# A change to a kernel

A Trainium2 kernel in raw Bass. Each change is traced through the code before it is run; then its result is given, and at the end why.

## The inputs

From the reference program:

~~~python
D_MODEL = 1024
BATCH = 1
SEQ = 1024
DEPTH = 1
PLE_DIM = 256
ATTN_HEADS = 8
ATTN_KV_HEADS = 2
ATTN_HEAD_DIM = 64
ATTN_GROUPS = ATTN_HEADS // ATTN_KV_HEADS
WINDOW = 128
ATTN_BLOCK = 128
ROPE_THETA = 10000.0
DN_HEADS = 4
DN_HEAD_DIM = 128
DN_CONV = 4
DN_CHUNK = 64
D_FF = 4 * D_MODEL
EPS = 1e-6
ATTN_Q = ATTN_HEADS * ATTN_HEAD_DIM
ATTN_KV = ATTN_KV_HEADS * ATTN_HEAD_DIM
DN_W = DN_HEADS * DN_HEAD_DIM
MIX_WIDTH = ATTN_Q + DN_W
SPLIT_SIZES = (ATTN_Q, ATTN_KV, ATTN_KV, DN_W, DN_W, DN_W, DN_W, DN_HEADS, DN_HEADS)
D_IN = sum(SPLIT_SIZES)
CONV_CH = 3 * DN_W
CHUNK = 64
N_META = 16
Q_BLOCK = 128
CONV_W = 256
CONV_K = 3
MLA_HEADS = 8
QK_NOPE = 64
QK_ROPE = 32
QK_HEAD = QK_NOPE + QK_ROPE
V_HEAD = 64
MLA_W = MLA_HEADS * V_HEAD
Q_RANK = 256
KV_RANK = 128
RET_HEADS = 4
RET_HEAD = 64
RET_W = RET_HEADS * RET_HEAD
D_MIX = CONV_W + MLA_W + RET_W
IN_SPLITS = (CONV_W, CONV_W, CONV_W, CONV_W, Q_RANK, KV_RANK, QK_ROPE, MLA_W, RET_W, RET_W, RET_W, RET_W)
def setup_inputs(seed=0):
    out = dict(first_inputs(seed))
    for name, value in second_inputs(seed + 1).items():
        if name != "x":
            out[name + "_2"] = value
    return out
def setup_inputs(seed=0):
    import zlib
    import numpy as np
    out = dict(_drawn_inputs(seed))
    spreads = {}
    factors = {'norm_mix': 3.377,
     'dn_norm': 5.652,
     'sinks': 8.0,
     'norm_mlp': 2.946,
     'norm_ple': 173.474,
     'conv_b_2': 33.397,
     'q_a_norm_2': 8.0,
     'kv_a_norm_2': 8.0,
     'q_norm_2': 8.0,
     'k_norm_2': 8.0,
     'ret_norm_2': 14.861}
    for name, (base, spread) in spreads.items():
        noise = np.random.default_rng([zlib.crc32(name.encode()), seed]).standard_normal(out[name].shape)
        drawn = base * np.exp(spread * noise) if base else spread * noise
        out[name] = __import__('jax').numpy.asarray(drawn.astype(out[name].dtype))
    for name, factor in factors.items():
        out[name] = (out[name] * factor).astype(out[name].dtype)
    return out
~~~

## The kernel

This version passes the check below. Parts that the changes do not touch are left out, as marked.

~~~python
from contextlib import ExitStack
import numpy as np
import concourse.bass as bass
from concourse import mybir
F32 = mybir.dt.float32
F32R = mybir.dt.float32r
ALU = mybir.AluOpType
ACT = mybir.ActivationFunctionType
AX = mybir.AxisListType
EPS = 1e-6
T = 1024
NB = 8
NMETA = 16
T2 = T + NMETA
BIG = 1e30
class Queues:
# ... lines 17 to 23 left out
    def mark(self, name):
        pass
# ... lines 26 to 29 left out
        after, self.held[eng] = list(after) + self.held[eng], []
# ... lines 31 to 36 left out
    def op(self, eng, fn, after=(), signal=True):
        waits = self._waits(eng, after)
        if signal:
            self.count[eng] += 1
        self.lists[eng].append((fn, waits, (self.sems[eng], 1) if signal else None))
        return (eng, self.count[eng])
    def dma(self, name, out, in_, after=()):
# ... lines 44 to 62 left out
        self.aps, self.use, self.n = aps, [[] for _ in aps], 0
# ... lines 64 to 67 left out
def layout_vec():
    cols, at = {}, 0
    for name, n in (("g_mix", 8), ("g_mlp", 8), ("g_ple", 8), ("g_fin", 8), ("g_ln2", 8), ("conv", 48),
                    ("conv2", 6), ("convb2", 2), ("gqa", 2), ("gkv", 1), ("dnn", 128), ("sinks", 8),
# ... lines 72 to 82 left out
def layout_c2():
    cols, at = {}, 0
    for name, n in (("rmask", 512), ("g128", 2), ("m64", 256), ("kvd", 4), ("qd", 4), ("mkvd", 4), ("cosr", 9 * 32), ("sinr", 9 * 32),
# ... lines 86 to 89 left out
def build(nc, ap, ctx):
    Q = Queues(nc, ctx)
    op = Q.op
    base = 16512
    def at(name, off, shape, dt=F32):
        return nc.alloc_sbuf_tensor_at(name, [128] + list(shape), dt, offset=base + off)
# ... lines 96 to 114 left out
    eps = fixed("eps", [4])
    ba = fixed("ba", [NB, 8])
    sm = {n: fixed(n, [32]) for n in ("beta", "gdec", "gcum", "eg", "nbeg", "dlast", "kdsc", "ssk", "rk", "sso", "sp1", "sp2")}
    ssq, rq_ = sm["sp1"], sm["sp2"]
# ... lines 119 to 132 left out
    def X(name, off, shape, dt=F32):
# ... lines 134 to 143 left out
    ps = ctx.enter_context(nc.psum_tensor("ps", [128, 8 * 512], F32))
    banks = [Bank(ps[:, 512 * i:512 * i + 512]) for i in range(8)]
    def bc(a, shape):
        return a.to_broadcast(shape)
# ... lines 148 to 151 left out
    t_eps = op("pool", lambda e: e.memset(eps[:, 0:1], EPS))
    t_eps = op("pool", lambda e: e.memset(eps[:, 1:2], 128 * EPS))
    t_eps = op("pool", lambda e: e.memset(eps[:, 2:3], 1.0))
# ... lines 155 to 159 left out
    def wload(i):
        if i < len(panels) and i not in wtok["loaded"]:
            src, nk, ncol = panels[i]
            dst = raw[i % 2][:, 0:nk * ncol].rearrange("p (k n) -> p k n", k=nk)
            after = wtok["split"].get(i - 2, [])
            wtok["loaded"][i] = Q.dma(f"d_w{i % 2}", dst, src, after)
# ... lines 166 to 183 left out
    def mm3(out, i, tile, ncol, xh, xl, first, last, after):
# ... lines 185 to 188 left out
        return op("pe", lambda e: e.matmul(out, l, xh, start=False, stop=last), signal=last)
    dense_turn = [0]
    def dense_bank():
        b = banks[dense_turn[0] % 4]
        dense_turn[0] += 1
        return b
# ... lines 195 to 200 stand in the diff
        for c0, c1_ in cols:
            b = dense_bank()
            for k in range(nk):
# ... lines 204 to 209 stand in the diff
    def transposes(bank, pairs, after):
        after = list(after) + list(bank.free)
        t = None
        for n, (o_, i_) in enumerate(pairs):
            p = i_.shape[0]
            t = op("pe", lambda e, o_=o_, i_=i_, p=p: e.transpose(o_, i_, ident[0:p, 0:p]),
                   after if n == 0 else [], signal=(n == len(pairs) - 1))
        return t
# ... lines 218 to 222 left out
    def stats(acc, after, dst, n, scale, bias):
        out = []
        for c0 in range(0, n, 512):
# ... lines 226 to 229 left out
            t = op("act", lambda e, b=b, c0=c0, c1_=c1_: e.activation(dst[:, c0:c1_], b.ap[:, 0:c1_ - c0], ACT.Sqrt,
                                                                     scale=scale, bias=bias), [t, t_eps])
            b.free = [t]
            out.append(op("dve", lambda e, c0=c0, c1_=c1_: e.reciprocal(dst[:, c0:c1_], dst[:, c0:c1_]), [t]))
        return out
    w_in_order = [("ba", 2696)] + [("dk", 1280 + 128 * j) for j in range(4)] + \
        [("dq", 768 + 128 * j) for j in range(4)] + [("dv", 1792 + 128 * j) for j in range(4)] + \
# ... lines 237 to 252 left out
        if g + 1 < NG:
            up_panels(g + 1)
        down_panels(g)
# ... lines 256 to 262 stand in the diff
    for j in range(8):
        wpanel("w_out_2", 0, 8, 128 * j, 128)
    xt = M("xt", 0, [NB, T])
# ... lines 266 to 271 left out
    for k in range(8):
        for hf in range(2):
# ... lines 274 to 279 left out
            a = op("act", lambda e, b=b, dh=dh, g=g: e.activation(dh, b.ap, ACT.Copy, scale=g), [t, t_vec])
# ... lines 281 to 287 left out
            else:
                p = op("pool", lambda e, s=s, acc=acc: e.tensor_tensor(acc, acc, s[:], ALU.add), [q, t_acc[hf]])
# ... lines 290 to 293 left out
    t_rst = stats(sqacc, list(t_acc), RST, T, 1.0 / T, eps[:, 0:1])
    Q.mark("start")
# ... lines 296 to 304 left out
    accs = Ring([M("fm0", 56, [T]), M("fm1", 60, [T])])
    t_pad = op("pool", lambda e: e.memset(fmc[:, 0:3], 0.0), t_acc)
    fmc_use = [t_pad]
    def evac_scaled(dst):
        toks = []
        def f(ps, c, t, use=()):
            d, r = dst[:, c[0]:c[1]], RST[:, c[0]:c[1]]
            k = op("dve", lambda e: e.tensor_tensor(d, ps, r, ALU.mult), [t, t_rst[c[0] // 512]] + list(use))
            toks.append(k)
            return k
        return f, toks
    def to_tokens(src, after, evac):
        t = None
        for hf in range(2):
            b = misc_bank()
# ... lines 320 to 325 stand in the diff
        f, toks = evac_scaled(fm)
        dense(x1, lambda ps, c, t: f(ps, c, t, use))
        def ev(ps, b0, t):
# ... lines 329 to 335 stand in the diff
    gt = {}
    def do_gates():
        bb, aa = ba[:, :, 0:4], ba[:, :, 4:8]
        s1, s2 = sm["sp1"], sm["sp2"]
        gt["beta"] = op("act", lambda e: e.activation(v84(beta), bb, ACT.Sigmoid), t_ba)
        t1 = op("dve", lambda e: e.tensor_tensor(aa, aa, bc(V("dtb").unsqueeze(1), [128, NB, 4]), ALU.add), t_ba + [t_vec])
        t2 = op("dve", lambda e: e.scalar_tensor_tensor(v84(s1), aa, -1.0, aa, ALU.mult, ALU.max), [t1])
        t2 = op("act", lambda e: e.activation(s1[:], s1[:], ACT.Exp, scale=-1.0), [t2])
        t2 = op("act", lambda e: e.activation(s1[:], s1[:], ACT.Ln, bias=eps[:, 2:3]), [t2, t_eps])
        t3 = op("dve", lambda e: e.scalar_tensor_tensor(v84(s2), aa, 0.0, v84(s1), ALU.max, ALU.add), [t1, t2])
        t4 = op("act", lambda e: e.activation(eps[:, 3:4], eps[:, 2:3], ACT.Copy), [t_eps])
        na = op("act", lambda e: e.activation(s1[:, 0:4], V("alog"), ACT.Exp), [t3, t_vec])
        t5 = op("dve", lambda e: e.scalar_tensor_tensor(v84(gdec), v84(s2), -1.0, bc(s1[:, 0:4].unsqueeze(1), [128, NB, 4]),
                                                        ALU.mult, ALU.mult), [t3, na, t4])
        b = misc_bank()
        op("pe", lambda e: e.matmul(b.ap[:, 0:32], C1("tri"), gdec[:], start=True, stop=True), [t5, t_c1] + b.free, signal=False)
        t6 = op("pe", lambda e: e.matmul(b.ap[:, 32:64], ones[:], gdec[:], start=True, stop=True), [t_ones])
        x_ = op("act", lambda e: e.activation(dlast[:], b.ap[:, 32:64], ACT.Exp), [t6])
        c = op("dve", lambda e: e.tensor_copy(gcum[:], b.ap[:, 0:32]), [t6, x_])
        d = op("dve", lambda e: e.tensor_tensor(kdsc[:], b.ap[:, 32:64], gcum[:], ALU.subtract), [c])
        y = op("act", lambda e: e.activation(eg[:], gcum[:], ACT.Exp), [c])
        gt["kdsc"] = op("act", lambda e: e.activation(kdsc[:], kdsc[:], ACT.Exp), [d])
        gt["nbeg"] = op("dve", lambda e: e.scalar_tensor_tensor(nbeg[:], beta[:], -1.0, eg[:], ALU.mult, ALU.mult), [y, gt["beta"]])
        gt["gcum"], gt["dlast"], gt["eg"] = c, x_, y
        b.free = [d, x_]
    t_tm = {"k": [], "q": [], "v": []}
    def do_conv(kind, j):
        i, fm, use = accs.take()
# ... lines 364 to 369 stand in the diff
        for tap in range(1, 4):
            t = op("dve", lambda e, tap=tap: e.scalar_tensor_tensor(fm[:], fmc[:, tap:T + tap], w[:, tap:tap + 1], fm[:], ALU.mult, ALU.add), [t])
        fmc_use[:] = [t]
        t = op("act", lambda e: e.activation(fm[:], fm[:], ACT.Silu), [t])
        dst = {"q": tqh, "k": tkh, "v": tv}[kind]
        got = []
        def ev(ps, b0, t):
            d = dst[:, b0:b0 + 4, j, :]
            if kind == "v":
                bb = bc(v84(beta)[:, b0:b0 + 4, j].unsqueeze(2), [128, 4, 128])
                k = op("dve", lambda e: e.tensor_tensor(d, ps, bb, ALU.mult), [t, gt["beta"], t_rst[0]])
            else:
# ... lines 382 to 400 stand in the diff
        dst = tkh if kind == "k" else tqh
        t = op("act", lambda e: e.activation(r[:], ss[:], ACT.Sqrt, scale=sc, bias=bi), t_tm[kind] + [t_eps, gt["nbeg"]])
        t = op("dve", lambda e: e.reciprocal(r[:], r[:]), [t])
        out = []
        for b in range(NB):
            d = dst[:, b, :, :]
            s_ = bc(r[:, 4 * b:4 * b + 4].unsqueeze(2), [128, 4, 128])
            out.append(op("pool", lambda e, d=d, s_=s_: e.tensor_tensor(d, d, s_, ALU.mult), [t]))
        t_tm[kind] = out
    t_aq, t_ak, t_av, t_tz = [], [], [], [None] * NB
    def do_plain(kind, j):
# ... lines 412 to 417 stand in the diff
                ks = []
                for u in range(2):
                    h = 2 * j + u
                    s_ = (h % 4) * 2 + h // 4
                    d = tq[:, b0:b0 + 4, 64 * s_:64 * s_ + 64]
                    k = op("act", lambda e, d=d, u=u: e.activation(d, p2[:, :, u, :], ACT.Copy), [t])
                t_aq.append(k)
            elif kind == "dz":
                d = tz[:, b0:b0 + 4, 128 * j:128 * j + 128]
                k = op("act", lambda e: e.activation(d, ps, ACT.Silu), [t])
                w = bc(V("dnn").unsqueeze(1), [128, 4, 128])
                for b in range(4):
                    t_tz[b0 + b] = op("pool", lambda e: e.tensor_tensor(d, d, w, ALU.mult), [k, t_vec]) if b == 0 else t_tz[b0]
            else:
                d = (tk if kind == "ak" else tav)[:, b0:b0 + 4, :]
# ... lines 433 to 439 stand in the diff
        n = view.shape[0]
        cb, sb_ = bc(cos.unsqueeze(1), [n, nh, half]), bc(sin.unsqueeze(1), [n, nh, half])
        w = [x[0:n, 0:nh * half].rearrange("p (h d) -> p h d", h=nh) for x in tmp]
        t1 = op(eng, lambda e: e.tensor_tensor(w[0], a, cb, ALU.mult), after)
        t2 = op(eng, lambda e: e.tensor_tensor(w[1], b, sb_, ALU.mult), after)
        t3 = op(eng, lambda e: e.tensor_tensor(w[2], b, cb, ALU.mult), after)
        t4 = op(eng, lambda e: e.tensor_tensor(w[3], a, sb_, ALU.mult), after)
        t5 = op(eng, lambda e: e.tensor_tensor(a, w[0], w[1], ALU.subtract), [t2, t4])
        return op(eng, lambda e: e.tensor_tensor(b, w[2], w[3], ALU.add), [t4, t5])
    for n_, (kind, c0) in enumerate(w_in_order):
# ... lines 450 to 464 stand in the diff
    sinv = C1("sin").rearrange("p (b d) -> p b d", b=NB)
    t_q, t_k = [], []
    for b in range(NB):
        first = t_aq + t_ak + fmc_use + [t_c1]
        t_q.append(rope(tq[:, b, :].rearrange("p (h d) -> p h d", h=8), 8, 32, cosv[:, b, :], sinv[:, b, :], "dve", rt,
                        first + t_q[-1:] + t_k[-1:]))
        t_k.append(rope(tk[:, b, :].rearrange("p (h d) -> p h d", h=2), 2, 32, cosv[:, b, :], sinv[:, b, :], "dve", rt,
# ... lines 472 to 475 left out
    def XS(name, shape):
# ... lines 477 to 479 left out
        h = X(name, xo[0], shape)
# ... lines 481 to 497 left out
    def attn_block(i, tkT):
# ... lines 499 to 505 left out
        si, s_, suse = sc.take()
# ... lines 507 to 509 left out
        yield
        for half in range(2):
# ... lines 512 to 520 left out
            for kv in range(2):
                b = banks[2 * half + kv]
                for u in range(2):
                    sl = 2 * (2 * half + u) + kv
                    k = op("dve", lambda e, b=b, u=u, sl=sl: e.tensor_tensor_reduce(
                        s_[:, sl, 0:n], b.ap[:, 256 * u:256 * u + n], C1("am")[:, 256 - n:256], 0.125,
                        V("sinks")[:, sl:sl + 1], ALU.add, ALU.max, mm[:, sl:sl + 1]), [ts[kv], t_c1, t_vec] + suse)
                    tmax.append(k)
                b.free = [k]
            yield
        k1 = op("dve", lambda e: e.tensor_scalar(ng, mm, -1.0, None, ALU.mult), tmax)
        k2 = op("dve", lambda e: e.tensor_tensor(sk, V("sinks"), mm, ALU.subtract), tmax)
        te = [op("act", lambda e: e.activation(sk, sk, ACT.Exp), [k2])]
        for sl in range(8):
            te.append(op("act", lambda e, sl=sl: e.activation(s_[:, sl, 0:n], s_[:, sl, 0:n], ACT.Exp, bias=ng[:, sl:sl + 1],
                                                              accum_out=dn[:, sl:sl + 1]), [k1]))
        k3 = op("dve", lambda e: e.tensor_tensor(dn, dn, sk, ALU.add), te)
        k3 = op("dve", lambda e: e.reciprocal(rc, dn), [k3])
        pi, p_, puse = pT.take()
        yield
        tp = []
        for c in range(4):
            b = banks[c]
            prs = [(b.ap[:, 256 * u + 128 * x:256 * u + 128 * x + 128], s_[:, 2 * c + u, 128 * x:128 * x + 128])
# ... lines 545 to 555 left out
        sc.use[si] = [t]
        yield
# ... lines 558 to 565 left out
        pT.use[pi] = [t]
        qTb.use[qi] = [t]
        dst = tq[:, i, :].rearrange("p (u g d) -> p g u d", u=2, g=4)
        src = b.ap.rearrange("p (g u d) -> p g u d", u=2, g=4)
        for u in range(2):
            rcb = bc(rc.rearrange("p (g u) -> p g u", u=2)[:, :, u].unsqueeze(2), [128, 4, 64])
            k = op("dve", lambda e, u=u, rcb=rcb: e.tensor_tensor(dst[:, :, u, :], src[:, :, u, :], rcb, ALU.mult), [t, k3])
        b.free = [k]
        t_attn[i] = k
        yield
    def attention():
# ... lines 577 to 583 left out
        yield
        for i in range(NB):
            yield from attn_block(i, tkT)
    prep_out = {}
    def prep(i):
        g4 = gcum[:, 4 * i:4 * i + 4]
# ... lines 590 to 594 left out
        t = transposes(b4, [(b4.ap[:, 128 * h:128 * h + 128], tkh[:, i, h, :]) for h in range(4)], t_tm["k"])
        tkt = op("act", lambda e: e.activation(k_[:], h4(b4), ACT.Copy), [t] + kuse)
        tkd = op("pool", lambda e: e.tensor_tensor(tkh[:, i, :, :], tkh[:, i, :, :], bc(kdsc[:, 4 * i:4 * i + 4].unsqueeze(2), [128, 4, 128]), ALU.mult),
                 [t, gt["kdsc"]])
        b4.free = [tkt]
        t = transposes(b5, [(b5.ap[:, 128 * h:128 * h + 128], tqh[:, i, h, :]) for h in range(4)], t_tm["q"])
# ... lines 601 to 603 left out
        yield
        id4 = bc(ident[:].unsqueeze(1), [128, 4, 128])
        t = op("dve", lambda e: e.tensor_tensor(dg[:], id4, bc(g4.unsqueeze(2), [128, 4, 128]), ALU.mult), [gt["gcum"], t_id] + prep_out.get("dg", []))
        tg = op("pe", lambda e: e.matmul(b4.ap, ones[:], dg[:].rearrange("p h s -> p (h s)"), start=True, stop=True), [t] + b4.free)
        prep_out["dg"] = [tg]
        for h in range(4):
            k1 = op("dve", lambda e, h=h: e.scalar_tensor_tensor(dd[:, h, :], h4(b4)[:, h, :], g4[:, h:h + 1], C1("ms"), ALU.subtract, ALU.add), [tg])
# ... lines 611 to 632 left out
        tt = op("dve", lambda e: e.tensor_tensor(Tm[:], Tm[:], id4, ALU.add), [k])
# ... lines 634 to 636 left out
        for lv in range(6):
# ... lines 638 to 640 left out
            for h in range(4):
                ev = Tm[:, h, :].rearrange("p (c u w) -> p c u w", u=2, w=w)[:, :, 0, :]
# ... lines 643 to 650 left out
            tt = op("dve", lambda e, even=even, w=w: e.tensor_tensor(even, even, b5.ap[:, 0:256].rearrange("p (c w) -> p c w", w=w), ALU.subtract), [t])
# ... lines 652 to 660 left out
    def scan(i):
# ... lines 662 to 712 left out
        sq = tkh[:, i, :, :]
# ... lines 714 to 747 left out
    def split_tokens(groups, ncols=T):
        toks = {}
        for k, c0, pairs, after in groups:
# ... lines 751 to 777 left out
        i, s, use = ring.take()
# ... lines 779 to 785 left out
        ring.use[i] = [p]
# ... lines 787 to 790 left out
    for n in range(8):
# ... lines 792 to 800 left out
        def ev(ps, c, t, n=n, txr=txr):
# ... lines 802 to 809 left out
    def norm_split(g, ntok, off=0):
        toks = {}
# ... lines 812 to 834 left out
    def up(g):
        for f in range(G):
            def ev(ps, c, t, f=f):
# ... lines 838 to 849 left out
    def down(g):
        for j in range(4):
            i = next_panel()
            for u in range(2):
                n = 2 * j + u
                def ev(ps, c, t, n=n):
# ... lines 856 to 895 left out
    for n in range(8):
        got = {}
        def ev_g(ps, c, t, got=got):
# ... lines 899 to 903 left out
        def ev_p(ps, c, t, got=got, n=n):
# ... lines 905 to 914 left out
        for c0 in (0, 512):
# ... lines 916 to 918 left out
            q = op("act", lambda e, s=s, src=src, gf=gf: e.activation(s[:], src, ACT.Square, scale=gf), use)
# ... lines 920 to 922 left out
            else:
                p = op("pool", lambda e, s=s, a2=a2: e.tensor_tensor(a2, a2, s[:], ALU.add), [q] + tacc2[c0])
            tacc2[c0] = [p]
            sqn.use[i] = [p]
    Q.mark("ple")
# ... lines 928 to 931 left out
    mt_ = M("meta", 60, [T])
    t_m = Q.dma("d_m", mt_[0:NMETA, :], ap["meta"], [("pool", Q.count["pool"])] + ple_done)
# ... lines 934 to 938 left out
    t_r1 = stats(acc1, tacc[0] + tacc[512], R1, T, 1.0 / T, eps[:, 0:1])
    t_rst = []
    for hf in range(2):
# ... lines 942 to 947 left out
        k = op("act", lambda e, s=s: e.activation(RST[:, s], RST[:, s], ACT.Sqrt, scale=1.0 / T, bias=eps[:, 0:1]), [k])
        k = op("dve", lambda e, s=s: e.reciprocal(RST[:, s], RST[:, s]), [k])
# ... lines 950 to 953 left out
    k = op("act", lambda e: e.activation(ms[0:NMETA, 1:2], ms[0:NMETA, 0:1], ACT.Sqrt, scale=1.0 / T, bias=eps[0:NMETA, 0:1]), [k])
    k = op("dve", lambda e: e.reciprocal(ms[0:NMETA, 1:2], ms[0:NMETA, 1:2]), [k])
# ... lines 956 to 958 left out
    g3 = bc(V("g_ln2").unsqueeze(2), [128, 8, 16])
# ... lines 960 to 976 left out
    ro = M("ro", 40, [NB, 256])
    rk = M("rk", 48, [NB + 1, 256])
    rv = M("rv", 57, [NB + 1, 256])
    trz = M("trz", 66, [NB, 256])
    fms = Ring([M(f"f2_{i}", 74 + 4.125 * i, [T2 + 2]) for i in range(3)])
    cnv = M("cnv", 86.5, [T2 + 2])
    u2 = lambda k, c0: utok[(k, 0 if c0 < NMETA else (NMETA if c0 < 512 + NMETA else 512 + NMETA))]
    def scaled(dst, off, got, use=()):
        def f(ps, c, t):
            d = dst[:, c[0] + off:c[1] + off]
            if c[0] < NMETA:
                k = op("dve", lambda e: e.tensor_copy(d, ps), [t] + list(use))
            else:
                r = RST[:, c[0] - NMETA:c[1] - NMETA]
                k = op("dve", lambda e: e.tensor_tensor(d, ps, r, ALU.mult), [t, t_rst[(c[0] - NMETA) // 512]] + list(use))
            got.append(k)
            return k
# ... lines 994 to 996 left out
    def conv2(j):
        w = V("conv2")[:, 3 * j:3 * j + 3]
        ix, fx, use = fms.take()
        gx = []
        dense(u2, scaled(fx, 2, gx, use), cols=REAL2 + META2)
        ic, fc, use = fms.take()
        z = op("pool", lambda e: e.memset(fc[:, 0:2], 0.0), use)
        gc = []
        dense(u2, scaled(fc, 2, gc, use), cols=REAL2 + META2)
        k = op("pool", lambda e: e.tensor_tensor(fc[:, 2:T2 + 2], fc[:, 2:T2 + 2], fx[:, 2:T2 + 2], ALU.mult), gx + gc)
        fms.use[ix] = [k]
        y = cnv[:, 0:T]
        k = op("dve", lambda e: e.tensor_scalar(y, fc[:, NMETA:NMETA + T], w[:, 0:1], V("convb2")[:, j:j + 1], ALU.mult, ALU.add), [k, z, t_vec] + cnv_use)
        for tap in (1, 2):
            k = op("dve", lambda e, tap=tap: e.scalar_tensor_tensor(y, fc[:, NMETA + tap:NMETA + tap + T], w[:, tap:tap + 1], y, ALU.mult, ALU.add), [k])
        fms.use[ic] = [k]
        ib, fb, use = fms.take()
        gb = []
        dense(u2, scaled(fb, 2, gb, use), cols=REAL2)
        k = op("pool", lambda e: e.tensor_tensor(y, y, fb[:, NMETA + 2:T2 + 2], ALU.mult), gb + [k])
        fms.use[ib] = [k]
        iz, fz, use = fms.take()
        gz = []
        dense(u2, scaled(fz, 2, gz, use), cols=REAL2)
        a = op("act", lambda e: e.activation(fz[:, NMETA + 2:T2 + 2], fz[:, NMETA + 2:T2 + 2], ACT.Silu), gz)
        k = op("pool", lambda e: e.tensor_tensor(yc[:, j, :], y, fz[:, NMETA + 2:T2 + 2], ALU.mult), [k, a])
        fms.use[iz] = [k]
        cnv_use[:] = [k]
        t_yc.append(k)
    def to_tokens2(fm, after, evac, meta):
        for hf in range(2):
            b = misc_bank()
            t = transposes(b, [(b.ap[:, 128 * j:128 * j + 128], fm[:, NMETA + 512 * hf + 128 * j:NMETA + 512 * hf + 128 * j + 128]) for j in range(4)], after)
            b.free = [evac(b.ap.rearrange("p (b f) -> p b f", b=4), 4 * hf, 4, 128, t)]
        if meta:
            b = misc_bank()
            t = transposes(b, [(b.ap[0:NMETA, 0:128], fm[:, 0:NMETA])], after)
            b.free = [evac(b.ap[:, 0:128].rearrange("p (b f) -> p b f", b=1), NB, 1, NMETA, t)]
        return t
    def tokens_of(dst, lo, hi, d0, meta, func=None, gate=None):
        got = []
        def ev(ps, b0, nb, rows, t):
            d = dst[0:rows, b0:b0 + nb, d0:d0 + hi - lo]
            k = op("act", lambda e: e.activation(d, ps[0:rows, :, lo:hi], func or ACT.Copy), [t])
            got.append(k)
            if gate is not None:
                got.append(op("pool", lambda e: e.tensor_tensor(d.rearrange("p b (h d) -> p b h d", d=64), d.rearrange("p b (h d) -> p b h d", d=64), gate, ALU.mult), [k, t_vec]))
            return k
        return ev, got
    def panel_tokens(outs, meta):
        i, fm, use = fms.take()
        g = []
        dense(u2, scaled(fm, 0, g, use), cols=REAL2 + (META2 if meta else ()))
        def ev(ps, b0, nb, rows, t):
            k = None
# ... lines 1052 to 1069 stand in the diff
        dense(u2, scaled(fm, 0, g, use), cols=REAL2)
        def ev(ps, b0, nb, rows, t, j=j):
            d = trz[:, b0:b0 + nb, 128 * j:128 * j + 128]
            k = op("act", lambda e: e.activation(d, ps, ACT.Silu), [t])
            for h in range(2):
# ... lines 1075 to 1081 stand in the diff
    rt2 = [M(f"rt2_{i}", 91 + 0.5 * i, [128]) for i in range(4)]
    kdt = M("kdt", 93, [256])
    rqT = [M(f"rqT{i}", 94 + i, [2, 128]) for i in range(1)]
    rkT = [M(f"rkT{i}", 95 + i, [2, 128]) for i in range(1)]
    rS = M("rS", 96, [4, 128])
    rC = M("rC", 98, [256])
# ... lines 1088 to 1100 stand in the diff
        kd3 = kdt[0:rows].rearrange("p (h d) -> p h d", h=4)
        k = op("pool", lambda e: e.tensor_tensor(kd3, src_k, dec, ALU.mult), after + st_free["kdt"])
        b = misc_bank()
        for h in range(4):
            t = op("pe", lambda e, h=h: e.matmul(b.ap[64 * (h % 2):64 * (h % 2) + 64, 64 * (h // 2):64 * (h // 2) + 64],
                                                 kdt[0:rows, 64 * h:64 * h + 64], rv[0:rows, vb, 64 * h:64 * h + 64], start=True, stop=True),
                   [k] + t_rv + b.free, signal=(h == 3))
        st_free["kdt"] = [t]
        pv = b.ap[:, 0:128].rearrange("p (u e) -> p u e", u=2)
        if first:
            k = op("dve", lambda e: e.tensor_copy(rR[:], pv), [t])
        else:
            for u in range(2):
                k = op("dve", lambda e, u=u: e.scalar_tensor_tensor(rR[:, u, :], rR[:, u, :], C2("g128")[:, u:u + 1], pv[:, u, :], ALU.mult, ALU.add),
                       [t] + st_free["R"])
# ... lines 1116 to 1132 stand in the diff
        r2 = rS[:].rearrange("p (c u) s -> p u c s", u=2)
        for u in range(2):
            for c in range(2):
                t = op("pe", lambda e, u=u, c=c: e.matmul(b2[u].ap[:, 128 * c:128 * c + 128], k_[64 * u:64 * u + 64, c, :], q_[64 * u:64 * u + 64, c, :],
                                                          start=True, stop=True), [a1, a2] + b2[u].free, signal=(c == 1))
# ... lines 1138 to 1143 stand in the diff
            for c in range(2):
                t = op("pe", lambda e, u=u, c=c: e.matmul(b3[u].ap[:, 64 * c:64 * c + 64], q_[64 * u:64 * u + 64, c, :], rR[64 * u:64 * u + 64, c, :],
                                                          start=True, stop=True), [a1, state] + b3[u].free, signal=(c == 1))
            st_free["R"] = [t]
            qd = bc(C2("qd").rearrange("p (c u) -> p u c", u=2)[:, u, :].unsqueeze(2), [128, 2, 64])
            dc = rC[:].rearrange("p (c u e) -> p u c e", u=2, e=64)[:, u, :, :]
            kc.append(op("dve", lambda e, u=u, dc=dc, qd=qd: e.tensor_tensor(dc, b3[u].ap[:, 0:128].rearrange("p (c e) -> p c e", c=2), qd, ALU.mult),
# ... lines 1151 to 1156 stand in the diff
                   ks + t_rv + bo.free, signal=(h == 3))
        st_free["S"] = [t]
        k = op("dve", lambda e: e.tensor_tensor(ro[:, i, :], bo.ap[:, 0:256], rC[:], ALU.add), [t] + kc)
        st_free["C"] = [k]
        bo.free = [k]
        p = op("pool", lambda e: e.tensor_tensor(rso[:], ro[:, i, :], ro[:, i, :], ALU.mult), [k] + st_free["o"])
# ... lines 1163 to 1179 stand in the diff
        Q.hold(e_, ret_done)
    tmz = M("tmz", 48, [NB, 512])
    kr = M("kr", 96, [NB + 1, 32])
    fms = Ring([M(f"f3_{i}", 76.25 + 4.125 * i, [T2 + 2]) for i in range(2)])
    t_kr, t_mz = [], []
    ev_kr, got = tokens_of(kr, 0, 32, 0, True)
    ev_m, got2 = tokens_of(tmz, 32, 128, 0, False, ACT.Silu)
    def ev_mz(ps, b0, nb, rows, t):
        return ev_m(ps, b0, nb, rows, t) if rows == 128 else ev_kr_last[0]
    ev_kr_last = [None]
    def ev_krx(ps, b0, nb, rows, t):
# ... lines 1191 to 1205 stand in the diff
    mst = M("mst", 97.25, [72])
    mq, mkv = mst[:, 0:8], mst[:, 8:17]
    tsq = []
# ... lines 1209 to 1218 left out
    k = op("act", lambda e, b=b: e.activation(mq, b.ap[:, 0:8], ACT.Sqrt, scale=1.0 / 256, bias=eps[:, 0:1]), [t])
    k = op("act", lambda e, b=b: e.activation(mkv[:, 0:8], b.ap[:, 8:16], ACT.Sqrt, scale=1.0 / 128, bias=eps[:, 0:1]), [t])
    k = op("act", lambda e, b=b: e.activation(mkv[0:NMETA, 8:9], b.ap[0:NMETA, 16:17], ACT.Sqrt, scale=1.0 / 128, bias=eps[0:NMETA, 0:1]), [t])
    b.free = [k]
    k = op("dve", lambda e: e.reciprocal(mst[:, 0:16], mst[:, 0:16]), [k])
    t_lat = op("dve", lambda e: e.reciprocal(mst[0:NMETA, 16:17], mst[0:NMETA, 16:17]), [k])
# ... lines 1225 to 1227 left out
    cqH, cqL = X("cqH", 0, [2, T], F32R), X("cqL", 8 * KA, [2, T], F32R)
    uqH, uqL = X("uqH", 16 * KA, [2, 768], F32R), X("uqL", 22 * KA, [2, 768], F32R)
    ckH, ckL = X("ckH", 51712, [T2], F32R), X("ckL", 51712 + 4160, [T2], F32R)
    ukH = X("ukH", 51712 + 8320, [1024], F32R)
    ukL = M("ukL", 97.75, [1024], F32R)
    uqr = X("uqr", 28 * KA, [2, 768])
    ukr = X("ukr", 34 * KA, [1024])
    d_uq = Q.dma("d_uq", uqr[:], ap["w_uq"].rearrange("(k p) n -> p k n", p=128), x_free)
    d_uk = Q.dma("d_uk", ukr[:], ap["w_ukv"], x_free)
    def split_to(dh, dl, src, g, after):
# ... lines 1238 to 1240 left out
        a = op("act", lambda e: e.activation(dh, src, ACT.Copy, scale=g), after)
# ... lines 1242 to 1257 left out
    for i in range(NB):
# ... lines 1259 to 1275 left out
        k = op("dve", lambda e, s3=s3, st8=st8: e.tensor_reduce(st8, s3, AX.X, ALU.add), [p])
        sq_use[i % 2] = [k]
        k = op("dve", lambda e, st8=st8: e.tensor_scalar(st8, st8, 96 * EPS, None, ALU.add), [k])
        k = op("act", lambda e, st8=st8: e.activation(st8, st8, ACT.Sqrt), [k])
        k = op("dve", lambda e, st8=st8: e.reciprocal(st8, st8), [k])
        k = op("dve", lambda e, q3=q3, st8=st8: e.tensor_tensor(q3, q3, bc(st8.unsqueeze(2), [128, 8, 96]), ALU.mult), [k, p])
        p = op("pool", lambda e, q3=q3: e.tensor_tensor(q3, q3, bc(V("qn").unsqueeze(1), [128, 8, 96]), ALU.mult), [k, t_vec])
        t_qm.append(rope(q3[:, :, 64:96], 8, 16, cosm[:, i, :], sinm[:, i, :], "dve", rt3, [p] + t_qm[-1:]))
    uq_done = pe_now()
    Q.mark("uq")
    kTm = X("kTm", 0, [8, T2])
    vm = X("vm", 33280, [NB + 1, 512])
# ... lines 1288 to 1293 left out
    for rows, bsl in ((128, slice(0, NB)), (NMETA, slice(NB, NB + 1))):
        nb = bsl.stop - bsl.start
        src, dst = kr[0:rows, bsl, :], krs[0:rows, bsl, :]
        p = op("pool", lambda e, src=src, dst=dst: e.tensor_tensor(dst, src, src, ALU.mult), t_kr)
        k = op("dve", lambda e, dst=dst, rows=rows, bsl=bsl: e.tensor_reduce(kr2[0:rows, bsl], dst, AX.X, ALU.add), [p])
        g = bc(V("kn")[0:rows, 64:96].unsqueeze(1), [rows, nb, 32])
# ... lines 1300 to 1303 left out
    for bb in range(NB + 1):
        rows = 128 if bb < NB else NMETA
        t_krr.append(rope(kr[0:rows, bb:bb + 1, :], 1, 16, cosm[0:rows, bb, :], sinm[0:rows, bb, :], "dve", rk4, t1 + t_krr[-1:]))
    t_kT, t_v = [], []
    kt_use = [[], []]
    ksq, ksq_use = X("ksq", 51712 + 12416, [512]), []
    for bb in range(NB + 1):
# ... lines 1311 to 1314 left out
        for u in range(2):
# ... lines 1316 to 1325 left out
            dv = vm[0:rows, bb, 256 * u:256 * u + 256].rearrange("p (h d) -> p h d", h=4)
            a = op("act", lambda e, dv=dv, p4=p4, r=r: e.activation(dv, p4[:, :, 1, :], ACT.Copy, scale=r), [t, t_lat])
            dk = kt[0:rows, 4 * u:4 * u + 4, 0:64]
            k = op("dve", lambda e, dk=dk, p4=p4, r=r: e.tensor_scalar(dk, p4[:, :, 0, :], r, None, ALU.mult), [t, a] + kt_use[bb % 2])
# ... lines 1330 to 1332 left out
        ss = mst[0:rows, 56 + 8 * (bb % 2):64 + 8 * (bb % 2)]
        sqd = ksq[0:rows].rearrange("p (h d) -> p h d", h=8)
        p = op("pool", lambda e, kn=kn, sqd=sqd: e.tensor_tensor(sqd, kn, kn, ALU.mult), [k] + ksq_use)
        k = op("dve", lambda e, ss=ss, sqd=sqd: e.tensor_reduce(ss, sqd, AX.X, ALU.add), [p])
        ksq_use[:] = [k]
        k = op("dve", lambda e, ss=ss, bb=bb, rows=rows: e.tensor_scalar(ss, ss, kr2[0:rows, bb:bb + 1], None, ALU.add), [k])
        k = op("act", lambda e, ss=ss, rows=rows: e.activation(ss, ss, ACT.Sqrt, scale=1.0 / 96, bias=eps[0:rows, 0:1]), [k])
        k = op("dve", lambda e, ss=ss: e.reciprocal(ss, ss), [k])
        krb = bc(kr[0:rows, bb:bb + 1, :], [rows, 8, 32])
        k1 = op("dve", lambda e, kt=kt, rows=rows, ss=ss, krb=krb: e.tensor_tensor(kt[0:rows, :, 64:96], krb, bc(ss.unsqueeze(2), [rows, 8, 32]), ALU.mult),
                [k, t_krr[bb]] + kt_use[bb % 2])
        k2 = op("dve", lambda e, kn=kn, ss=ss, rows=rows: e.tensor_tensor(kn, kn, bc(ss.unsqueeze(2), [rows, 8, 64]), ALU.mult), [k])
        p2 = op("pool", lambda e, kn=kn, rows=rows: e.tensor_tensor(kn, kn, bc(V("kn")[0:rows, 0:64].unsqueeze(1), [rows, 8, 64]), ALU.mult), [k2])
# ... lines 1346 to 1382 left out
    def scores(j):
# ... lines 1384 to 1389 left out
        for x in range(0, n, 512):
            c1_ = min(n, x + 512)
            last = c1_ == n
# ... lines 1393 to 1402 left out
        s_ = sP[j % 2]
# ... lines 1404 to 1407 left out
    def turn_p(j):
        i, h = units[j]
        a, n, rg, s_ = info[j]
# ... lines 1411 to 1417 left out
        k1 = op("act", lambda e: e.activation(p_[0:NMETA, 8, :], rg[0:NMETA, 128 * (i + 1):128 * (i + 2)], ACT.Copy), [t] + pP_use[j % 2])
# ... lines 1419 to 1424 left out
    def values(j):
        i, h = units[j]
        k1, k, p_ = info[j]
# ... lines 1428 to 1477 left out
    for n in range(8):
        got = []
        def ev(ps_, c, t, n=n, got=got):
# ... lines 1481 to 1494 left out
    Q.end = [ot_use[i][0] for i in range(3)]
# ... lines 1496 to 1578 left out
        Q = build(nc, ap, ctx)
# ... lines 1580 to 1607 left out
~~~

## The check

Each version is built for the chip and then run in the instruction-level simulator with its race detector on. The run must end, and the outputs must be finite and agree with the reference within bounds. A version can fail by a data race, a semaphore race, a deadlock, NaN or inf, wrong values, a read of memory that it has not written, or a refusal by the build. The simulator fills memory that was never written with NaN and refuses most reads of bytes that still belong to an earlier tile.

## Change 1, to the kernel above

~~~diff
--- before.py
+++ after.py
@@ -195,6 +195,16 @@
     ALL = ((0, 512), (512, 1024))
     REAL2 = ((NMETA, 512 + NMETA), (512 + NMETA, T2))
     META2 = ((0, NMETA),)
+    filler = []
+    def fill():
+        if filler:
+            try:
+                next(filler[0])
+            except StopIteration:
+                filler.pop(0)
+    def drain():
+        while filler:
+            fill()
     def dense(xtok, evac, nk=8, cols=ALL, x=None, panel=None, tile=0, step=128):
         i = next_panel() if panel is None else panel
         xh, xl = x or (XH, XL)
@@ -204,6 +214,8 @@
                 after = wtok["split"][i] + list(b.free) + xtok(k, c0) if k == 0 else xtok(k, c0)
                 t = mm3(b.ap[:, 0:c1_ - c0], i, tile + step * k, 128, xh[:, k, c0:c1_], xl[:, k, c0:c1_],
                         k == 0, k == nk - 1, after)
+                if k % 2:
+                    fill()
             wtok["used"][i] = t
             b.free = [evac(b.ap[:, 0:c1_ - c0], (c0, c1_), t)]
         return t
@@ -256,7 +268,7 @@
     for j in range(8):
         wpanel("w_ple_gate", 0, 8, 128 * j, 128)
         wpanel("w_ple_proj", 0, 2, 128 * j, 128)
-    IN2 = [0, 512, 256, 768, 128, 640, 384, 896] + [1952 + 128 * j for j in range(8)] + \
+    IN2 = [1952 + 128 * j for j in range(8)] + [0, 512, 256, 768, 128, 640, 384, 896] + \
         [1408 + 128 * j for j in range(4)] + [1824] + [1024, 1152, 1280]
     for c0 in IN2:
         wpanel("w_in_2", 0, 8, c0, 128)
@@ -320,6 +332,11 @@
             t = transposes(b, [(b.ap[:, 128 * j:128 * j + 128], src[:, 512 * hf + 128 * j:512 * hf + 128 * j + 128]) for j in range(4)], after)
             b.free = [evac(b.ap.rearrange("p (b f) -> p b f", b=4), 4 * hf, t)]
         return t
+    later = []
+    def flush():
+        todo, later[:] = list(later), []
+        for f in todo:
+            f()
     t_ba = []
     def do_ba():
         i, fm, use = accs.take()
@@ -329,7 +346,9 @@
             k = op("dve", lambda e: e.tensor_copy(ba[:, b0:b0 + 4, :], ps[:, :, 120:128]), [t])
             t_ba.append(k)
             return k
-        accs.use[i] = [to_tokens(fm, toks, ev)]
+        def turn():
+            accs.use[i] = [to_tokens(fm, toks, ev)]
+        later.append(turn)
     beta, gdec, gcum, eg, nbeg, dlast, kdsc = (sm[n] for n in ("beta", "gdec", "gcum", "eg", "nbeg", "dlast", "kdsc"))
     def v84(a):
         return a[:].rearrange("p (b h) -> p b h", b=NB)
@@ -364,6 +383,9 @@
         nonlocal_use = list(fmc_use)
         f, toks = evac_scaled(fmc[:, 3:T + 3])
         dense(x1, lambda ps, c, t: f(ps, c, t, nonlocal_use))
+        flush()
+        if kind == "k" and j == 0:
+            do_gates()
         ch = {"q": 0, "k": 4, "v": 8}[kind] + j
         w = V("conv")[:, 4 * ch:4 * ch + 4]
         t = op("dve", lambda e: e.tensor_scalar(fm[:], fmc[:, 0:T], w[:, 0:1], None, ALU.mult), toks + use + [t_pad, t_vec])
@@ -382,19 +404,24 @@
                 k = op("act", lambda e: e.activation(d, ps, ACT.Copy), [t])
             got.append(k)
             return k
-        tt = to_tokens(fm, [t], ev)
-        if kind == "v":
-            accs.use[i] = [tt]
-            t_tm["v"] += got
-            return
-        full = dst[:, :, j, :]
-        sq = fm[:].rearrange("p (b f) -> p b f", b=NB)
-        ss = sm["ssk"] if kind == "k" else ssq
-        s_ = v84(ss)[:, :, j]
-        t = op("pool", lambda e: e.tensor_tensor(sq, full, full, ALU.mult), got + [tt])
-        t = op("dve", lambda e: e.tensor_reduce(s_, sq, AX.X, ALU.add), [t, gt["gcum"]])
-        accs.use[i] = [t]
-        t_tm[kind] += [t]
+        silu = t
+        def turn():
+            tt = to_tokens(fm, [silu], ev)
+            if kind == "v":
+                accs.use[i] = [tt]
+                t_tm["v"] += got
+                return
+            full = dst[:, :, j, :]
+            sq = fm[:].rearrange("p (b f) -> p b f", b=NB)
+            ss = sm["ssk"] if kind == "k" else ssq
+            s_ = v84(ss)[:, :, j]
+            t = op("pool", lambda e: e.tensor_tensor(sq, full, full, ALU.mult), got + [tt])
+            t = op("dve", lambda e: e.tensor_reduce(s_, sq, AX.X, ALU.add), [t, gt["gcum"]])
+            accs.use[i] = [t]
+            t_tm[kind] += [t]
+            if j == 3:
+                do_l2(kind)
+        later.append(turn)
     def do_l2(kind):
         ss, r = (sm["ssk"], sm["rk"]) if kind == "k" else (ssq, rq_)
         sc, bi = (1.0, eps[:, 0:1]) if kind == "k" else (128.0, eps[:, 1:2])
@@ -412,6 +439,7 @@
         i, fm, use = accs.take()
         f, toks = evac_scaled(fm)
         dense(x1, lambda ps, c, t: f(ps, c, t, use))
+        flush()
         def ev(ps, b0, t):
             if kind == "aq":
                 p2 = ps.rearrange("p b (u d) -> p b u d", u=2)
@@ -433,7 +461,9 @@
                 k = op("act", lambda e: e.activation(d, ps, ACT.Copy), [t])
                 (t_ak if kind == "ak" else t_av).append(k)
             return k
-        accs.use[i] = [to_tokens(fm, toks, ev)]
+        def turn():
+            accs.use[i] = [to_tokens(fm, toks, ev)]
+        later.append(turn)
     rt = [M(f"rt{i}", 96 + 1 * i, [256]) for i in range(4)]
     def rope(view, nh, half, cos, sin, eng, tmp, after):
         a, b = view[:, :, 0:half], view[:, :, half:2 * half]
@@ -450,15 +480,12 @@
         if kind == "ba":
             do_ba()
         elif kind in ("dk", "dq", "dv"):
-            if kind == "dk" and n_ == 1:
-                do_gates()
             j = {"dk": c0 - 1280, "dq": c0 - 768, "dv": c0 - 1792}[kind] // 128
             do_conv(kind[1], j)
-            if j == 3 and kind != "dv":
-                do_l2(kind[1])
         else:
             j = {"aq": c0, "dz": c0 - 2304}.get(kind, 0) // 128
             do_plain(kind, j)
+    flush()
     x_free = [("pe", Q.count["pe"])]
     Q.mark("inproj")
     cosv = C1("cos").rearrange("p (b d) -> p b d", b=NB)
@@ -1052,18 +1079,17 @@
             for f in outs:
                 k = f(ps, b0, nb, rows, t)
             return k
-        t = to_tokens2(fm, g, ev, meta)
-        fms.use[i] = [t]
+        flush()
+        def turn():
+            fms.use[i] = [to_tokens2(fm, g, ev, meta)]
+        later.append(turn)
     Q.mark("norm2")
-    conv2(0)
-    conv2(1)
-    Q.mark("conv2")
     t_rq, t_rk, t_rv, t_rz = [], [], [], []
     for dst, lst, meta in ((ro, t_rq, False), (rk, t_rk, True), (rv, t_rv, True)):
         for j in range(2):
             ev, got = tokens_of(dst, 0, 128, 128 * j, meta)
             panel_tokens([ev], meta)
-            lst += got
+            lst.append(got)
     for j in range(2):
         i, fm, use = fms.take()
         g = []
@@ -1075,7 +1101,12 @@
                 dh = d[:, :, 64 * h:64 * h + 64]
                 t_rz.append(op("pool", lambda e, dh=dh: e.tensor_tensor(dh, dh, bc(V("rn").unsqueeze(1), [128, nb, 64]), ALU.mult), [k, t_vec]))
             return k
-        fms.use[i] = [to_tokens2(fm, g, ev, False)]
+        flush()
+        def turn(i=i, fm=fm, g=g, ev=ev):
+            fms.use[i] = [to_tokens2(fm, g, ev, False)]
+        later.append(turn)
+    flush()
+    t_rq, t_rk, t_rv = (sum(x, []) for x in (t_rq, t_rk, t_rv))
     Q.mark("inr")
     cosr = C2("cosr").rearrange("p (b d) -> p b d", d=32)
     sinr = C2("sinr").rearrange("p (b d) -> p b d", d=32)
@@ -1088,13 +1119,15 @@
     rR = M("rR", 99, [2, 64])
     rss = M("rss", 99.5, [32])
     rso = M("rso", 100, [256])
-    last = []
     r_q, r_k = [], []
-    for b in range(NB):
-        r_q.append(rope(ro[:, b, :].rearrange("p (h d) -> p h d", h=4), 4, 32, cosr[:, b, :], sinr[:, b, :], "dve", rt2, t_rq + last))
-        r_k.append(rope(rk[:, b, :].rearrange("p (h d) -> p h d", h=4), 4, 32, cosr[:, b, :], sinr[:, b, :], "dve", rt2, t_rk + [r_q[-1]]))
-        last = [r_k[-1]]
-    r_k.append(rope(rk[0:NMETA, NB, :].rearrange("p (h d) -> p h d", h=4), 4, 32, cosr[0:NMETA, NB, :], sinr[0:NMETA, NB, :], "dve", rt2, t_rk + last))
+    def turn_qk(b, last):
+        if b < NB:
+            r_q.append(rope(ro[:, b, :].rearrange("p (h d) -> p h d", h=4), 4, 32, cosr[:, b, :], sinr[:, b, :], "dve", rt2, t_rq + last))
+            last = [r_q[-1]]
+        n = 128 if b < NB else NMETA
+        k = rope(rk[0:n, b, :].rearrange("p (h d) -> p h d", h=4), 4, 32, cosr[0:n, b, :], sinr[0:n, b, :], "dve", rt2, t_rk + last)
+        r_k.append(k)
+        return k
     def c4(name, rows=128):
         return bc(C2(name)[0:rows].unsqueeze(2), [rows, 4, 64])
     def kv_state(src_k, dec, rows, vb, first, after):
@@ -1116,17 +1149,19 @@
         b.free = [k]
         return k
     st_free = {"kdt": [], "R": [], "S": [], "q": [], "C": [], "o": []}
-    t_state = kv_state(rk[0:NMETA, NB, :].rearrange("p (h d) -> p h d", h=4), c4("mkvd", NMETA), NMETA, NB, True, [r_k[-1]])
     t_ro, t_rss = [], []
     def ret_block(i):
         state = t_state_box[0]
+        turn_qk(i, [r_k[-1]])
+        yield
         b = misc_bank()
-        t = transposes(b, [(b.ap[:, 128 * c:128 * c + 128], (ro if c < 2 else rk)[:, i, 128 * (c % 2):128 * (c % 2) + 128]) for c in range(4)], [r_q[i], r_k[i]])
+        t = transposes(b, [(b.ap[:, 128 * c:128 * c + 128], (ro if c < 2 else rk)[:, i, 128 * (c % 2):128 * (c % 2) + 128]) for c in range(4)], [r_q[i], r_k[i + 1]])
         q_, k_ = rqT[0], rkT[0]
         p4 = b.ap.rearrange("p (c s) -> p c s", c=4)
         a1 = op("act", lambda e: e.activation(q_[:], p4[:, 0:2, :], ACT.Copy), [t] + st_free["q"])
         a2 = op("act", lambda e: e.activation(k_[:], p4[:, 2:4, :], ACT.Copy), [t] + st_free["q"])
         b.free = [a2]
+        yield
         b2 = [misc_bank(), misc_bank()]
         ks = []
         mk = C2("rmask").rearrange("p (h s) -> p h s", h=4).rearrange("p (c u) s -> p u c s", u=2)
@@ -1138,6 +1173,7 @@
             ks.append(op("dve", lambda e, u=u: e.tensor_tensor(r2[:, u, :, :], b2[u].ap[:, 0:256].rearrange("p (c s) -> p c s", c=2), mk[:, u, :, :], ALU.mult),
                          [t] + st_free["S"]))
             b2[u].free = [ks[-1]]
+        yield
         b3 = [misc_bank(), misc_bank()]
         kc = []
         for u in range(2):
@@ -1151,6 +1187,7 @@
                          [t] + st_free["C"]))
             b3[u].free = [kc[-1]]
         st_free["q"] = [t]
+        yield
         bo = misc_bank()
         for h in range(4):
             t = op("pe", lambda e, h=h: e.matmul(bo.ap[:, 64 * h:64 * h + 64], rS[:, h, :], rv[:, i, 64 * h:64 * h + 64], start=True, stop=True),
@@ -1163,17 +1200,29 @@
         k2 = op("dve", lambda e: e.tensor_reduce(rss[:, 4 * i:4 * i + 4], rso[:].rearrange("p (h d) -> p h d", h=4), AX.X, ALU.add), [p])
         st_free["o"] = [k2]
         t_rss.append(k2)
+        yield
         if i + 1 < NB:
-            t_state_box[0] = kv_state(rk[:, i, :].rearrange("p (h d) -> p h d", h=4), c4("kvd"), 128, i, False, [r_k[i]])
-    t_state_box = [t_state]
-    for i in range(NB):
-        ret_block(i)
-    k = op("act", lambda e: e.activation(rss[:], rss[:], ACT.Sqrt, scale=1.0 / 64, bias=eps[:, 0:1]), t_rss)
-    k = op("dve", lambda e: e.reciprocal(rss[:], rss[:]), [k])
-    for i in range(NB):
-        d3 = ro[:, i, :].rearrange("p (h d) -> p h d", h=4)
-        k1 = op("dve", lambda e, i=i, d3=d3: e.tensor_tensor(d3, d3, bc(rss[:, 4 * i:4 * i + 4].unsqueeze(2), [128, 4, 64]), ALU.mult), [k])
-        t_ro.append(op("pool", lambda e, i=i: e.tensor_tensor(ro[:, i, :], ro[:, i, :], trz[:, i, :], ALU.mult), [k1] + t_rz))
+            t_state_box[0] = kv_state(rk[:, i, :].rearrange("p (h d) -> p h d", h=4), c4("kvd"), 128, i, False, [r_k[i + 1]])
+            yield
+    t_state_box = [None]
+    def retention():
+        k = turn_qk(NB, [])
+        yield
+        t_state_box[0] = kv_state(rk[0:NMETA, NB, :].rearrange("p (h d) -> p h d", h=4), c4("mkvd", NMETA), NMETA, NB, True, [k])
+        yield
+        for i in range(NB):
+            yield from ret_block(i)
+        k = op("act", lambda e: e.activation(rss[:], rss[:], ACT.Sqrt, scale=1.0 / 64, bias=eps[:, 0:1]), t_rss)
+        k = op("dve", lambda e: e.reciprocal(rss[:], rss[:]), [k])
+        for i in range(NB):
+            d3 = ro[:, i, :].rearrange("p (h d) -> p h d", h=4)
+            k1 = op("dve", lambda e, i=i, d3=d3: e.tensor_tensor(d3, d3, bc(rss[:, 4 * i:4 * i + 4].unsqueeze(2), [128, 4, 64]), ALU.mult), [k])
+            t_ro.append(op("pool", lambda e, i=i: e.tensor_tensor(ro[:, i, :], ro[:, i, :], trz[:, i, :], ALU.mult), [k1] + t_rz))
+    filler.append(retention())
+    conv2(0)
+    conv2(1)
+    Q.mark("conv2")
+    drain()
     Q.mark("ret")
     ret_done = [(e_, Q.count[e_]) for e_ in ("pe", "act", "dve", "pool")]
     for e_ in ("act", "dve", "pool"):
@@ -1191,15 +1240,17 @@
         ev_kr_last[0] = ev_kr(ps, b0, nb, rows, t)
         return ev_kr_last[0]
     panel_tokens([ev_krx, ev_mz], True)
-    t_kr, t_mz = got, got2
+    t_kr, t_mz = got, [got2]
     for lo, d0 in ((0, 96), (0, 224), (0, 352), (96, 480)):
         ev, got = tokens_of(tmz, lo, 128, d0, False, ACT.Silu)
         panel_tokens([ev], False)
-        t_mz += got
+        t_mz.append(got)
     fcq = [M(f"fcq{i}", 64 + 4.0625 * i, [T2]) for i in range(3)]
     t_fc = [[], [], []]
     for j in range(3):
         dense(u2, scaled(fcq[j], 0, t_fc[j]), cols=REAL2 + (META2 if j == 2 else ()))
+        flush()
+    t_mz = sum(t_mz, [])
     x_free = pe_now()
     Q.mark("in2b")
     fsq = [M(f"fsq{i}", 76.25 + 4.125 * i, [T2]) for i in range(3)]
~~~

### Trace

**Step 1. Hunks in order.**
- `filler`, `fill`, `drain`: a generator queue. `dense` calls `fill()` after each odd `k`, inside an open accumulation group on `dense_bank()` banks 0-3.
- `IN2`: the eight 1952.. panels move ahead of the eight conv panels.
- `later`/`flush`: postpone `to_tokens` in `do_ba`, `do_conv` and `do_plain`, affecting `accs.use`, `t_ba`, `t_tm`, `t_aq` and so on.
- `do_gates` moves into `do_conv("k", 0)` after `flush()`; `do_l2` moves into the j == 3 turn.
- `panel_tokens` and the `trz` loop postpone `to_tokens2`; token lists become lists of lists, summed later.
- `conv2(0)` and `conv2(1)` move after the panels and run with `retention()` as filler; `r_k` gains an offset of one.
- Tail: the latent panels get flushes, and `t_mz` is summed after them.

**Step 2. Do panels still meet their consumers?** The new `IN2` starts with eight panels at 1952... The consumers are ro 2, rk 2, rv 2, trz 2, which is eight. Then `conv2(0)` makes four dense calls (0, 512, 256, 768) and `conv2(1)` four (128, 640, 384, 896). The remaining 1408.., 1824 and 1024.. keep their places. The retention filler calls no `dense`, so it cannot consume a panel out of turn. The orders agree.

**Step 3. Does a two-slot ring survive a turn postponed by one panel?** `accs` has two slots.
- Trip 0 (ba): takes slot 0, and its turn is stored.
- Trip 1 (dk0): takes slot 1, runs its dense, then `flush()` sets `accs.use[0]`.
- Trip 2 (dk1): takes slot 0 and reads that `use`. It then flushes turn 1, which sets `use[1]` before trip 3.

A middle trip n flushes n-1, which is the slot that n+1 takes. After the last trip the loop is followed by `flush()`, before `x_free = [("pe", Q.count["pe"])]`. In a conv trip, `fm` is written after the flush with `use` from the take, and the turn waits `[silu]`. The ring is kept.

**Step 4. Are the gates ready where they are read?** `do_ba`'s turn fills `t_ba` at the flush in dk0, and `do_gates()` follows on the next line, so its waits on `t_ba` are populated. The first use of `gt["gcum"]` is dk0's own turn, flushed in dk1. `do_l2("k")` runs in the turn of dk3, after `t_tm["k"]` holds all four tokens, and waits on `gt["nbeg"]`.

`sp1` and `sp2` serve both the gates and `ssq`/`rq_`. The q reduce into `sp1` waits `gt["gcum"]`, which follows the matmul of `gdec`, which follows t5, the last reader of `s1` and `s2`. The WAR is covered.

**Step 5. Late binding.** Functions are kept in `self.lists`, so lambdas may run later. In `do_conv`, `turn` has its own `t`, `full`, `sq` and `s_`, while the silu token is frozen as `silu`. `panel_tokens` is a function, so `i`, `fm`, `g` and `ev` belong to one call. The `trz` loop sits in the body of `build`, and there `def turn(i=i, fm=fm, g=g, ev=ev)` binds them. In `ret_block`, `b`, `b2`, `b3` and `bo` are never rebound, and `kv_state` has its own `b`. No lambda sees a wrong object.

**Step 6. Token lists.** `lst.append(got)` stores the list object, which `ev` fills during the flush. `flush()` then precedes `sum(x, [])`. In the tail, `t_kr, t_mz = got, [got2]` keeps references; the last of five panels is flushed after the first `fcq` dense, and `sum(t_mz, [])` comes after the loop. No wait list is taken empty.

**Step 7. Retention indices by hand.** `turn_qk(NB, [])` makes `r_k[0]` the meta entry. Block 0 calls `turn_qk(0, [r_k[-1]])`, giving `r_q[0]` and `r_k[1]`; its transposes wait `[r_q[i], r_k[i + 1]]`. Block 4 has `r_q[4]`, `r_k[5]`; block 7 has `r_q[7]`, `r_k[8]`. `kv_state` of block i waits `r_k[i + 1]`, which is the right entry.

`rt2` is shared: each rope waits the previous rope's last token, which waits t5 and t4, so the temporaries have been read. `state = t_state_box[0]` is read when block i starts, after `kv_state` of block i-1 was emitted. `rss` gets four columns from each of eight blocks before the Sqrt reads 32.

**Step 8. PE work inside an open group.** `fill()` puts start=True matmuls and transposes between a dense group's steps. The PSUM page states that `first_mm` clears bits over the output's bank and written quadrants only, so damage needs a shared bank. Dense uses `banks[dense_turn[0] % 4]`. Retention takes `misc_bank()`, whose body is left out; the printed lines show no overlap with banks 0-3. `conv2` itself takes no misc bank, so the `free` lists of misc banks change only inside the generator, in order. The dense token `t` is taken before `fill()`, so the evacuation waits on the right count.

**Step 9. Can the interleave deadlock?** Every token is a count already emitted on its engine, and `fill()` emits whole operations in Python order, so waits point backwards only. The fills number about 80, against roughly 50 yields; `drain()` finishes any rest, and `ret_done` is counted afterwards.

**Step 10. SBUF under the overlap of conv2 and retention.** `fms` covers 74 to about 86.4 KiB. `cnv` starts at 86.5 and holds 1042 × 4 = 4168 bytes, ending near 90.6. `rt2` starts at 91; `kdt` 93, `rqT` 94, `rkT` 95, `rS` 96-98, `rC` 98-99, `rR` 99, `rss` 99.5, `rso` 100-101. `ro`, `rk`, `rv` and `trz` lie in 40-74. They are disjoint.

The first three takes in `conv2(0)` get `fms` slots whose `use` is the PE token of the slot's last transposes, set by `flush()`. Its `z` memset and both evacuations wait on it.

**Step 11. Do moved panels write before norm2's meta work ends?** The ro panels use REAL2 only, so f2_1 and `ro` are written without a meta token, whereas formerly the first conv panel's META2 came earlier. The printed meta buffer is 60-64, overlapping `rv`, whose evacuations follow the rk META2 matmuls on PE. Other meta scratch is left out.

**Step 12. The tail flush.** Panel five uses f3_0 (76.25). Its transposes now come after dense(fcq0) rather than before. `fsq[0]` at 76.25 overlaps f3_0. If its writer waited only on `t_fc[0]`, the PE token behind that would no longer cover the transposes. The lines that write `fsq` are left out. An ACT writer would be behind the Silu evacuation that already waited on the transposes; any wait on a later PE count such as `x_free` also covers it. This place stays open, with no printed race.

**Step 13. Weighing.** Rings, gates, indices, panels and banks close on printed lines. The riskiest access is the transposes' read of f3_0 before `fsq` reuses it: `x_free = pe_now()` is taken after that flush, but whether the `fsq` writer relies on it is unseen. The riskiest printed access is the filler's PE work in an open group, closed by `dense_turn[0] % 4` against separate misc banks. The forecast is a pass; should it fail, a data race at step 12 or step 11 would be met first.

Verdict before the run: it passes the check (chance of passing: 62 in 100).

### Result

The version passed the check.

## Why change 1 passed

A near version failed with a data race:

~~~text
RaceCondition: Single-core race (core 0)
WRITE(rk_158) without proper synchronization with prior op READ(rk_158) which is PE instruction #7271, but this WRITE is only synchronized with PE instructions through #7256.
Prior Instruction I-8741 :  PE Matmult out=[dt.float32@ps_set+3840:[[4096, 128], [1, 128]]] in=[dt.float32@ident_49_set:[[128, 128], [1, 128]], dt.float32@rk_158_set:[[2304, 128], [1, 128]]] start_tensor_calc=True stop_tensor_calc=True is_transpose=True tile_size=(128, 128) tile_position=(0, 0) 
[cut]
~~~

From that version to this one:

~~~diff
--- before.py
+++ after.py
@@ -1156,5 +1156,5 @@
         yield
         b = misc_bank()
-        t = transposes(b, [(b.ap[:, 128 * c:128 * c + 128], (ro if c < 2 else rk)[:, i, 128 * (c % 2):128 * (c % 2) + 128]) for c in range(4)], [r_q[i], r_k[i]])
+        t = transposes(b, [(b.ap[:, 128 * c:128 * c + 128], (ro if c < 2 else rk)[:, i, 128 * (c % 2):128 * (c % 2) + 128]) for c in range(4)], [r_q[i], r_k[i + 1]])
         q_, k_ = rqT[0], rkT[0]
         p4 = b.ap.rearrange("p (c s) -> p c s", c=4)
~~~

The weak spot is the shift in `r_k`. `retention()` calls `turn_qk(NB, [])` first, so `r_k[0]` belongs to the meta block and block i's K rope is `r_k[i + 1]`. `ret_block` must therefore have its transposes wait for `[r_q[i], r_k[i + 1]]`, and the passing version does.

The near version waits for `r_k[i]`. In block 0 that is the meta rope. The other token, `r_q[0]`, comes before the K rope, because `turn_qk` sets `last = [r_q[-1]]` and only then ropes `rk`. Nothing holds the PE until the DVE rope has rewritten `rk[:, 0, :]` in place.

The message agrees. It shows a PE transpose with `ident_49_set` reading `rk_158_set` and writing at `ps_set+3840`, which is 7 × 512 + 256: bank 7, c = 2, the first K transpose. The read has no printed element offset, so block 0 is likely. The unordered WRITE of `rk` is likely one of that rope's last two operations; the part of the message shown does not print the writing instruction.

The deciding rule comes from the code and the message: a PE read of bytes that an earlier DVE operation rewrites must wait for that operation's token or one that covers it. The Trainium skill's architecture page adds that engines run in parallel and meet only through semaphores. On a chip the near version could transpose unrotated or half-rotated K (not run).

The trace in hindsight. Step 7 decided it: it made `r_k[0]` the meta entry and checked `[r_q[i], r_k[i + 1]]` for blocks 0, 4 and 7, the very line on which the near version differs. No step misjudges the race, but two overstate: step 1 puts every fill inside an open group, though the one at k = 7 comes after the stop matmul, and step 13 says the banks close on printed lines, though step 8 notes that the body of `misc_bank` is left out. Recounted: conv2 makes 2 × (12 + 12 + 8 + 8) = 80 fills, and retention has 2 + 7 × 6 + 5 = 49 yields; `cnv` ends near 90.6 KiB, below `rt2` at 91.

Steps 8, 11 and 12 rested in part on left-out lines: `misc_bank`, the meta scratch and the `fsq` writers. The pass settles all three for the checker. The message also shows one retention transpose in bank 7, outside dense banks 0-3. Step 13 ranked the open PSUM group as the riskiest printed access; the near run shows the index shift was a real one too.

To carry over. When a change emits one list entry earlier than before, recount every index into that token list, and check that each PE read of a buffer rotated in place waits for that same block's rope rather than the one before it.
